# A change to a kernel

A Trainium2 kernel in Tile for eight cores. Each change is traced through the code before it is run; then its result is given, and at the end why.

## The inputs

From the reference program:

~~~python
D_MODEL = 1024
BATCH = 1
SEQ = 2048
DEPTH = 1
GRID_W = 64
CTX_LEN = 256
N_MIXERS = 3
N_ATTN_LAYERS = len(range(0, DEPTH, N_MIXERS))
N_LRU_LAYERS = len(range(1, DEPTH, N_MIXERS))
N_CONV_LAYERS = len(range(2, DEPTH, N_MIXERS))
HEAD_DIM = 64
N_HEADS = D_MODEL // HEAD_DIM
N_KV_HEADS = 4
GROUP = N_HEADS // N_KV_HEADS
WINDOW = 128
BLOCK = 128
ROPE_BASE = 10000.0
D_RNN = D_MODEL
LRU_BLOCK_W = 256
N_LRU_BLOCKS = D_RNN // LRU_BLOCK_W
LRU_CONV_W = 4
LRU_CONV_PAD = (LRU_CONV_W // 2, LRU_CONV_W - 1 - LRU_CONV_W // 2)
LRU_C = 8.0
CONV_K = 31
CONV_PAD = (CONV_K // 2, CONV_K // 2)
N_EXPERTS = 16
D_FF_EXPERT = 2 * D_MODEL
EC_CAPACITY_FACTOR = 2
DEEPNORM_ALPHA = (2 * DEPTH) ** 0.25
DEEPNORM_BETA = (8 * DEPTH) ** -0.25
LN_EPS = 1e-5
NEG_INF = -1e30
kernel_name = "hybrid_interleaved_diffusion_trunk"
~~~

The reference program's inputs, by name, type and shape, before any split over the cores:

~~~text
x: bfloat16 [1, 2048, 1024]
c: bfloat16 [1, 1024]
ctx: bfloat16 [1, 256, 1024]
c_ctx: bfloat16 [1024]
ada_w: bfloat16 [1, 1024, 6144]
ada_b: bfloat16 [1, 6144]
ln1_g: bfloat16 [1, 1024]
ln1_b: bfloat16 [1, 1024]
ln2_g: bfloat16 [1, 1024]
ln2_b: bfloat16 [1, 1024]
attn_w_qkv: bfloat16 [1, 1024, 1536]
attn_sink: bfloat16 [1, 16]
attn_w_o: bfloat16 [1, 1024, 1024]
lru_w_in: bfloat16 [0, 1024, 2048]
lru_conv_w: bfloat16 [0, 4, 1024]
lru_conv_b: bfloat16 [0, 1024]
lru_gate_a_w: bfloat16 [0, 2, 4, 256, 256]
lru_gate_a_b: bfloat16 [0, 2, 1024]
lru_gate_x_w: bfloat16 [0, 2, 4, 256, 256]
lru_gate_x_b: bfloat16 [0, 2, 1024]
lru_lambda: bfloat16 [0, 2, 1024]
lru_w_out: bfloat16 [0, 1024, 1024]
conv_w_in: bfloat16 [0, 1024, 2048]
conv_b_in: bfloat16 [0, 2048]
conv_dw_w: bfloat16 [0, 31, 1024]
conv_dw_b: bfloat16 [0, 1024]
conv_ln_g: bfloat16 [0, 1024]
conv_ln_b: bfloat16 [0, 1024]
conv_w_out: bfloat16 [0, 1024, 1024]
conv_b_out: bfloat16 [0, 1024]
moe_router: bfloat16 [1, 1024, 16]
moe_w1: bfloat16 [1, 16, 1024, 2048]
moe_w3: bfloat16 [1, 16, 1024, 2048]
moe_w2: bfloat16 [1, 16, 2048, 1024]
~~~

## The kernel

This version passes the check below. Parts that the changes do not touch are left out, as marked.

~~~python
import contextlib
import numpy as np
import concourse.bass as bass
from concourse import mybir
from concourse.replica_groups import get_cc_xor_peer_info
BF = mybir.dt.bfloat16
F32 = mybir.dt.float32
U32 = mybir.dt.uint32
I32 = mybir.dt.int32
ALU = mybir.AluOpType
ACT = mybir.ActivationFunctionType
AX = mybir.AxisListType
ET = mybir.EngineType
ALL = [list(range(8))]
MESH = ("core_a", "core_b", "hbm")
ALPHA = 2.0 ** 0.25
EPS = 1e-5
CAP = 256
NREF = 4
WD = 1024
PIECES = [(0, 256), (256, 512), (512, 832), (832, 1024)]
def input_shard_spec():
    return {
        "moe_w1": (None, MESH, None, None),
        "moe_w3": (None, MESH, None, None),
        "moe_w2": (None, MESH, None, None),
    }
def _bf(a):
    import ml_dtypes
    return np.ascontiguousarray(a.astype(ml_dtypes.bfloat16))
def _rope_table():
    n = np.arange(2048)
    inv = 10000.0 ** (-np.arange(16, dtype=np.float64) / 16)
    ang = np.concatenate([(n // 64)[:, None] * inv, (n % 64)[:, None] * inv], axis=-1)
    c, s = np.cos(ang), np.sin(ang)
    return np.concatenate([c, c, -s, s], axis=-1).astype(np.float32)
def _mask_table():
    m = np.zeros((16, 128, 640), np.float32)
    q = np.arange(128)[:, None]
    k = np.arange(128)[None, :]
    for b in range(16):
        m[b, :, 256:384] = np.where((k >= q) & (b > 0), 0, -1e30)
        m[b, :, 512:640] = np.where((k <= q) & (b < 15), 0, -1e30)
    return _bf(m.reshape(2048, 640))
def _consts_bf():
    p = np.arange(128)
    ident = np.eye(128)
    ones = np.ones((128, 128))
    tri = (p[:, None] < p[None, :]).astype(np.float32)
    iota = np.broadcast_to(p + 1, (128, 128))
    blk = (p[:, None] // 64 == p[None, :] // 64).astype(np.float32)
    e6 = (p[:, None] // 3 == p[None, :] // 64).astype(np.float32)
    pcol = np.broadcast_to(p[:, None], (128, 32))
    g = np.arange(16)
    gcol = np.broadcast_to((((g % 2) * 8 + g // 2) * 128)[None, :, None], (128, 16, 2)).reshape(128, 32)
    return _bf(np.concatenate([ident, ones, tri, iota, blk, e6, pcol, gcol], axis=1))
def _consts_f32():
    p = np.arange(128)
    j = p % 64
    thr0 = np.where(j == 0, 0.0, 2.0 ** (j - 64.0))
    sel2 = np.stack([p == 0, p == 64], axis=1)
    mask2 = np.stack([p < 64, p >= 64], axis=1)
    return np.ascontiguousarray(
        np.concatenate([np.ones((128, 128)), sel2, j[:, None], thr0[:, None], mask2], axis=1).astype(np.float32)
    )
def kernel(tc, ins, outs):
    nc = tc.nc
    out = outs[0]
    V, S, G, PE = nc.vector, nc.scalar, nc.gpsimd, nc.tensor
# ... lines 70 to 80 left out
    def after(later, earlier):
        tc.add_manual_dep(
            later.ins, earlier.ins.name,
            mybir.DependencyInfo(mybir.DependencyClass.Sync, mybir.DependencyReason.DATA), reason="after",
        )
    def order(later, earlier):
        tc.add_manual_dep(
            later.ins, earlier.ins.name,
            mybir.DependencyInfo(mybir.DependencyClass.NoSync, mybir.DependencyReason.DATA), reason="order",
        )
    with (
        tc.tile_pool(name="keep", bufs=1) as keep,
        tc.tile_pool(name="wts", bufs=6) as wpool,
        tc.tile_pool(name="dr", bufs=1, space=bass.MemoryType.DRAM) as dram,
    ):
        cb = keep.tile([128, 832], BF, name="cb")
        cf = keep.tile([128, 134], F32, name="cf")
        ident, ones, tri, iota, blk = (cb[:, i * 128:(i + 1) * 128] for i in range(5))
        e6 = cb[0:6, 640:768]
        agd = dram.tile([2048, 1024], BF, name="agd")
        dense = [dram.tile([2048, b_ - a_], BF, name="dense%d" % i) for i, (a_, b_) in enumerate(PIECES)]
        rows_d = dram.tile([8, 512], F32, name="rows_d")
        vcd = dram.tile([256, 260], BF, name="vcd")
        rr1 = keep.tile([128, 2, 1024], F32, name="rr1")
        mvk = keep.tile([128, 2, 2], F32, name="mvk")
        rsk = keep.tile([128, 2], F32, name="rsk")
        g2r = keep.tile([128, 1024], F32, name="g2r")
        l1g = keep.tile([128, 1024], BF, name="l1g")
        l1b = keep.tile([128, 1024], BF, name="l1b")
        l2g = keep.tile([128, 1024], BF, name="l2g")
        l2b = keep.tile([128, 1024], BF, name="l2b")
        x2 = keep.tile([128, 2, 1024], BF, name="x2")
        aff = keep.tile([128, 8, 2, 2], F32, name="aff")
        a48 = keep.tile([128, 2, 16, 3], BF, name="a48")
        ares = keep.tile([128, 2, 2, 16], F32, name="ares")
        hb = keep.tile([48, 2, 128], BF, name="hb")
        rt = keep.tile([128, 8, 16], BF, name="rt")
        zt = keep.tile([128, 512], BF, name="zt")
        vals = keep.tile([128, 16, 2], F32, name="vals")
        hv = keep.tile([6, 8, 256], BF, name="hv")
        pw = keep.tile([128, 1], F32, name="pw")
        A2 = keep.tile([128, 1024], F32, name="A2")
        B2 = keep.tile([128, 1024], F32, name="B2")
        t2s = [keep.tile([128, 512], F32, name="t2%d" % i) for i in range(2)]
        nmr = keep.tile([128, 1], F32, name="nmr")
        def load_expert(e):
            lst, dm = {}, []
            for c in range(4):
                for nm in ("moe_w1", "moe_w3"):
                    t = wpool.tile([128, 8, 512], BF, name="wt", tag="wt")
# ... lines 131 to 134 left out
            for c in range(4):
                t = wpool.tile([128, 4, 1024], BF, name="wt", tag="wt")
# ... lines 137 to 141 left out
        with (
            tc.tile_pool(name="att", bufs=1) as at,
            tc.tile_pool(name="attw", bufs=2) as aw,
            tc.tile_pool(name="attw3", bufs=4) as aw3,
            tc.tile_pool(name="psS", bufs=2, space=bass.MemoryType.PSUM) as psS,
            tc.tile_pool(name="psP", bufs=2, space=bass.MemoryType.PSUM) as psP,
            tc.tile_pool(name="psO", bufs=2, space=bass.MemoryType.PSUM) as psO,
            contextlib.ExitStack() as es_,
            contextlib.ExitStack() as xs_,
        ):
            ea = es_.enter_context(tc.tile_pool(name="early", bufs=1))
            ew = es_.enter_context(tc.tile_pool(name="earlyw", bufs=2))
            crow = ea.tile([18, 128], BF, name="crow")
# ... lines 155 to 157 left out
            adaw1 = ea.tile([128, 8, 2, 128], BF, name="adaw1")
            nc.sync.dma_start(out=crow[16:18, :], in_=ins["ada_b"][0:1, bass.ds(pid * 256, 256)].rearrange("o (m f) -> (o m) f", m=2))
            nc.sync.dma_start(out=adaw1[:].rearrange("p k m f -> p k (m f)"), in_=ins["ada_w"][0][:, bass.ds(pid * 256, 256)].rearrange("(k p) f -> p k f", p=128))
            xt = at.tile([128, 2, 1024], BF, name="xt")
            xc = ea.tile([32, 1024], BF, name="xc")
            nc.sync.dma_start(out=xt[:], in_=x[bass.ds(off_own, 256), :].rearrange("(a p) d -> p a d", p=128))
            nc.sync.dma_start(out=xc[:], in_=ctx[bass.ds(pid * 32, 32), :])
            wqt = [wpool.tile([128, 8, 512], BF, name="wt", tag="wt") for _ in range(3)]
# ... lines 166 to 168 left out
            def warm(rhs, n, pool=psP, tag="pt", behind=None):
                wps = pool.tile([128, 512], F32, name="wps", tag=tag)
                for i in range(n):
                    w_i = PE.matmul(wps[:, 0:rhs.shape[-1]], zt[:, 0:128], rhs, start=True, stop=True)
                    if i == 0 and behind is not None:
                        order(w_i, behind)
            warm(zt[:], 6)
            G.memset(pw[:], -0.5)
            qz = at.tile([128, 2, 16, 128], BF, name="qz")
            G.memset(qz[:], 0.0)
            vO = at.tile([128, 2, 4, 65], BF, name="vO")
            vcx = ea.tile([32, 4, 65], BF, name="vcx")
            G.memset(vO[:, :, :, 64:65], 1.0)
            G.memset(vcx[:, :, 64:65], 1.0)
            modA = keep.tile([128, 2, 8, 2], F32, name="modA")
            cps = psO.tile([128, 18], BF, name="cps", tag="op")
            PE.transpose(cps[:], crow[:], ident[0:18, 0:18])
            ccol = ea.tile([128, 18], F32, name="ccol")
            V.tensor_copy(ccol[:], cps[:])
            th = ea.tile([128, 16], F32, name="th")
            S.activation(th[:], ccol[:, 0:16], ACT.Tanh, scale=0.5)
            V.tensor_scalar(th[:], th[:], 0.5, 0.5, op0=ALU.mult, op1=ALU.add)
            scol = ea.tile([128, 2, 8], BF, name="scol")
            V.tensor_mul(scol[:].rearrange("p c k -> p (c k)"), th[:], ccol[:, 0:16])
            warm(adaw1[:, 0:2].rearrange("p k m f -> p (k m f)"), 3)
            mps = psO.tile([128, 2, 2], F32, name="mps", tag="op")
# ... lines 195 to 197 left out
            mym = ea.tile([128, 2, 2], F32, name="mym")
            mym_i = V.tensor_tensor(mym[:], mps[:], ccol[:, 16:18].unsqueeze(2).to_broadcast([128, 2, 2]), op=ALU.add)
            tps = []
            for kk in range(2):
                tp = psP.tile([128, 4, 256], BF, name="tp", tag="pt")
                for k in range(4):
                    for t in range(2):
                        PE.transpose(tp[:, k, t * 128:(t + 1) * 128], xt[:, t, (kk * 4 + k) * 128:(kk * 4 + k + 1) * 128], ident)
                tps.append(tp)
            tpc = psO.tile([128, 8, 32], BF, name="tpc", tag="op")
            for k in range(8):
                PE.transpose(tpc[:, k, :], xc[:, k * 128:(k + 1) * 128], ident[0:32, 0:32])
            with tc.collective(replica_groups=ALL, shared_outs=[modA[:]], sems=1) as cc:
                (r,) = cc.sems
# ... lines 212 to 215 left out
            rope = ea.tile([128, 2, 128], F32, name="rope")
# ... lines 217 to 220 left out
            mask = at.tile([128, 2, 640], BF, name="mask")
            nc.sync.dma_start(out=mask[:], in_=d_mask[bass.ds(off_own, 256), :].rearrange("(a p) d -> p a d", p=128))
            brow = ea.tile([4, 128], BF, name="brow")
            orow = ea.tile([4, 128], BF, name="orow")
            bof = ea.tile([4, 128], F32, name="bof")
# ... lines 226 to 228 left out
            idf = ea.tile([128, 128], F32, name="idf")
            G.tensor_copy(idf[:], ident)
            sinkb = at.tile([128, 16], BF, name="sinkb")
            nc.sync.dma_start(out=sinkb[:], in_=ins["attn_sink"][0:1, :].to_broadcast([128, 16]))
            uT = ea.tile([128, 8, 256], BF, name="uT")
            uC = ea.tile([128, 8, 32], BF, name="uC")
            for kk in range(2):
                tp = tps[kk]
                for k in range(4):
                    K_ = kk * 4 + k
# ... lines 239 to 242 left out
            ucm = ea.tile([128, 8, 32], F32, name="ucm")
            V.tensor_tensor(ucm[:], tpc[:], modA[:, 1, :, 1:2].to_broadcast([128, 8, 32]), op=ALU.mult)
            V.tensor_tensor(uC[:], ucm[:], modA[:, 0, :, 1:2].to_broadcast([128, 8, 32]), op=ALU.add)
            kO = at.tile([128, 2, 2, 128], BF, name="kO")
            kH = at.tile([128, 2, 2, 128], BF, name="kH")
            vH = at.tile([128, 2, 4, 65], BF, name="vH")
            kC = at.tile([128, 8, 2, 32], BF, name="kC")
            vC = at.tile([128, 2, 260], BF, name="vC")
            kcx = ea.tile([128, 2, 32], BF, name="kcx")
            def rope_mul(ps3, cosb, s1, s2, nsh):
                ta = ew.tile([128, *nsh, 64], F32, name="ropa", tag="ropa")
                tb = ew.tile([128, *nsh, 64], F32, name="ropb", tag="ropb")
                V.tensor_tensor(ta[:], ps3, cosb, op=ALU.mult)
                V.tensor_tensor(tb[..., 0:32], ps3[..., 32:64], s1, op=ALU.mult)
                V.tensor_tensor(tb[..., 32:64], ps3[..., 0:32], s2, op=ALU.mult)
                return ta, tb
            kv = psS.tile([128, 2, 2, 256], F32, name="kv", tag="sp")
            kr = ea.tile([128, 2, 4, 64], BF, name="kr")
            for w in range(2):
# ... lines 262 to 264 left out
                if w == 0:
# ... lines 266 to 273 left out
                    kcp = psO.tile([128, 2, 32], F32, name="kcp", tag="op")
# ... lines 275 to 279 left out
            vcp = psO.tile([32, 256], F32, name="vcp", tag="op")
# ... lines 281 to 283 left out
            kp = psP.tile([128, 2, 2, 128], BF, name="kp", tag="pt")
            for i in range(2):
                for gp in range(2):
                    PE.transpose(kp[:, i, gp, :], kr[:, i, 2 * gp:2 * gp + 2, :].rearrange("p g d -> p (g d)"), ident)
            kO_i = V.tensor_copy(kO[:], kp[:])
            with tc.collective(replica_groups=ALL, shared_outs=[kC[:], kH[:], vH[:], vcd[:]], sems=3) as cc:
# ... lines 290 to 304 left out
            adaw2 = wpool.tile([128, 8, 512], BF, name="wt", tag="wt")
            after(nc.sync.dma_start(out=adaw2[:], in_=ins["ada_w"][0][:, bass.ds(pid * 512 + 2048, 512)].rearrange("(k p) f -> p k f", p=128)), kO_i)
            wo = at.tile([128, 8, 1024], BF, name="wo")
            wo_i = nc.sync.dma_start(out=wo[:], in_=ins["attn_w_o"][0].rearrange("(k p) f -> p k f", p=128))
            order(wo_i, vc_i)
            v16 = at.tile([16, 128], BF, name="v16")
            for i, nm in enumerate(("ln1_g", "ln1_b")):
# ... lines 312 to 318 left out
            for i_ in sm_i:
                order(i_, wo_i)
            qps = {}
            def qmm(b, h, pool, tag):
                qp = qps[b, h] = pool.tile([128, 512], F32, name="qp", tag=tag)
                for k in range(8):
                    order(PE.matmul(qp[:], uT[:, k, b * 128:b * 128 + 128], wqt[h][:, k, :], start=k == 0, stop=k == 7), kv_last)
            def qrope(b, h):
                ta, tb = rope_mul(
# ... lines 328 to 333 left out
                qr = ew.tile([128, 4, 2, 64], BF, name="qr", tag="qr")
# ... lines 335 to 340 left out
                tq = psP.tile([128, 4, 128], BF, name="tq", tag="pt")
                for i in range(4):
                    PE.transpose(tq[:, i, :], qr[:, i].rearrange("p s d -> p (s d)"), ident)
                V.tensor_copy(qz[0:64, b, h * 8:h * 8 + 4, :], tq[0:64])
                S.copy(qz[64:128, b, h * 8 + 4:h * 8 + 8, :], tq[64:128])
# ... lines 346 to 351 left out
            nsink = at.tile([128, 16], F32, name="nsink")
            G.tensor_scalar(nsink[:], sinkb[:], -1.0, None, op0=ALU.mult)
            g1r = at.tile([128, 1024], F32, name="g1r")
            nms = [aw.tile([128, 16], F32, name="nm", tag="nm") for _ in range(2)]
            obs = [aw.tile([128, 16, 64], BF, name="ob", tag="ob") for _ in range(2)]
            oTs = [aw.tile([128, 8, 128], BF, name="oT", tag="oT") for _ in range(2)]
            ops = {}
            def head(b, h):
                g, hh, gp = h // 4, h % 4, h // 8
                if hh == 0:
                    ops[b, g] = psO.tile([128, 4, 65], F32, name="op", tag="op")
                op = ops[b, g]
                sp = psS.tile([128, 1024], F32, name="sp", tag="sp")
# ... lines 365 to 370 left out
                sm = aw3.tile([128, 640], F32, name="sm", tag="sm")
# ... lines 372 to 375 left out
                p = aw3.tile([128, 640], BF, name="p", tag="p")
                S.activation(p[:], sm[:], ACT.Exp, bias=nms[b][:, h:h + 1], scale=-1.0)
                pt = psP.tile([128, 5, 128], BF, name="pt", tag="pt")
                for j in range(5):
                    PE.transpose(pt[:, j, :], p[:, j * 128:(j + 1) * 128], ident)
                pT = aw3.tile([128, 5, 128], BF, name="pT", tag="pT")
                if h % 2 == 0:
# ... lines 383 to 389 left out
            def finish(b, g):
                op, hs = ops[b, g], slice(g * 4, g * 4 + 4)
                es = aw.tile([128, 4], F32, name="es", tag="es")
                V.tensor_tensor(es[:], nms[b][:, hs], nsink[:, hs], op=ALU.subtract)
                S.activation(es[:], es[:], ACT.Exp)
                V.tensor_tensor(es[:], es[:], op[:, :, 64], op=ALU.add)
                V.reciprocal(es[:], es[:])
                V.tensor_tensor(obs[b][:, hs, :], op[:, :, 0:64], es[:].unsqueeze(2).to_broadcast([128, 4, 64]), op=ALU.mult)
                tq = psP.tile([128, 2, 128], BF, name="tq", tag="pt")
                for j in range(2):
                    PE.transpose(tq[:, j, :], obs[b][:, g * 4 + 2 * j:g * 4 + 2 * j + 2, :].rearrange("p a d -> p (a d)"), ident)
                S.copy(oTs[b][:, g * 2:g * 2 + 2, :], tq[:])
            sts = [aw.tile([128, 4, 6], F32, name="st", tag="st") for _ in range(2)]
            HALF = (slice(0, 512), slice(512, 1024))
            def proj(b, sl, yp, k0, k1):
                for k in range(k0, k1):
                    PE.matmul(yp, oTs[b][:, k, :], wo[:, k, sl], start=k == 0, stop=k == 7)
            def resid(b, i, sl, yp):
                V.scalar_tensor_tensor(rr1[:, b, sl], xt[:, b, sl], ALPHA, yp, op0=ALU.mult, op1=ALU.add)
                V.bn_stats(sts[b][:, i, :], rr1[:, b, sl])
            def stats(b):
                mv, rstd = mvk[:, b, :], rsk[:, b:b + 1]
                V.bn_aggr(mv, sts[b][:, 0:4 - 2 * b].rearrange("p a b -> p (a b)"))
                ve = aw.tile([128, 1], F32, name="ve", tag="ve")
                V.tensor_scalar(ve[:], mv[:, 1:2], EPS, None, op0=ALU.add)
                G.tensor_tensor(rstd, ve[:], pw[:], op=ALU.pow)
            def norm(b, n):
                sl, mv, rstd = HALF[n], mvk[:, b, :], rsk[:, b:b + 1]
                t2 = t2s[n]
                if b == 0 or n == 1:
                    if n == b:
                        V.scalar_tensor_tensor(nmr[:], mv[:, 0:1], -1.0, rstd, op0=ALU.mult, op1=ALU.mult)
                    G.tensor_scalar(t2[:], rr1[:, b, sl], rstd, nmr[:], op0=ALU.mult, op1=ALU.add)
                    G.tensor_tensor(t2[:], t2[:], A2[:, sl], op=ALU.mult)
                    G.tensor_tensor(x2[:, b, sl], t2[:], B2[:, sl], op=ALU.add)
                else:
                    order(V.scalar_tensor_tensor(t2[:], rr1[:, b, sl], mv[:, 0:1], A2[:, sl], op0=ALU.subtract, op1=ALU.mult), hb_i[0])
                    V.scalar_tensor_tensor(x2[:, b, sl], t2[:], rstd, B2[:, sl], op0=ALU.mult, op1=ALU.add)
            rhs_ = [aw.tile([128, 1024], BF, name="rh", tag="rh") for _ in range(2)]
            rTs = [aw.tile([128, 8, 128], BF, name="rT", tag="rT") for _ in range(2)]
            def route_cast(b, n):
                (S.copy if b and n == 0 else G.tensor_copy)(rhs_[b][:, HALF[n]], rr1[:, b, HALF[n]])
            def route(b, n, lp):
                xp = psP.tile([128, 4, 128], BF, name="xp", tag="pt")
                for k in range(4):
                    PE.transpose(xp[:, k, :], rhs_[b][:, n * 512 + k * 128:n * 512 + (k + 1) * 128], ident)
                S.copy(rTs[b][:, n * 4:n * 4 + 4, :], xp[:])
                if lp is not None:
                    logits(b, n * 4, n * 4 + 4, lp)
            def logits(b, k0, k1, lp):
                for k in range(k0, k1):
                    for i in range(2):
                        l_i = PE.matmul(lp[:], rTs[b][:, k, :], rr2[:, k, i, 0, :], start=k + i == 0, stop=k + i == 8)
                return l_i
            def route_fin(b, lp):
                E = V
                lu = aw.tile([128, 16], F32, name="lu", tag="lu")
                V.scalar_tensor_tensor(lu[:], c1n[:], mvk[:, b, 0:1], lp[:], op0=ALU.mult, op1=ALU.add)
                V.scalar_tensor_tensor(lu[:], lu[:], rsk[:, b:b + 1], c0[:], op0=ALU.mult, op1=ALU.add)
                lm = aw.tile([128, 1], F32, name="lm", tag="lm")
                V.tensor_reduce(lm[:], lu[:], AX.X, ALU.max, negate=True)
                ls = aw.tile([128, 1], F32, name="ls", tag="ls")
                ex = aw.tile([128, 16], F32, name="ex", tag="ex")
                S.activation(ex[:], lu[:], ACT.Exp, bias=lm[:], accum_out=ls[:])
                V.reciprocal(ls[:], ls[:])
                af = aw.tile([128, 16], F32, name="af", tag="af")
# ... lines 456 to 461 left out
            def route_out(b):
                hp_ = psP.tile([48, 128], BF, name="hp_", tag="pt")
                t_i = PE.transpose(hp_[:], a48[:, b].rearrange("p e c -> p (e c)"), ident)
                hb_i[0] = V.tensor_copy(hb[:, b, :], hp_[:])
                return t_i
            hb_i = [None]
            def route0():
                lp = psP.tile([128, 16], F32, name="lp", tag="pt")
                logits(0, 0, 8, lp)
                route_fin(0, lp)
            def proj0(n):
                sl = slice(n * 256, n * 256 + 256)
                yp = psP.tile([128, 256], F32, name="yp", tag="pt")
                proj(0, sl, yp[:], 0, 8)
                resid(0, n, sl, yp[:])
            wA = {}
            rr2 = at.tile([128, 8, 2, 2, 16], BF, name="rr2")
            c1n = at.tile([128, 16], F32, name="c1n")
            c0 = at.tile([128, 16], F32, name="c0")
            v32 = at.tile([16, 128], F32, name="v32")
            def router_cols():
                vT = psP.tile([128, 16], BF, name="vT", tag="pt")
                PE.transpose(vT[:], v16[:], ident[0:16, 0:16])
                ct = at.tile([128, 4, 8], F32, name="ct")
                V.tensor_copy(ct[:, 0:2].rearrange("p a k -> p (a k)"), vT[:])
                vF = psP.tile([128, 16], F32, name="vF", tag="pt")
# ... lines 488 to 492 left out
                ra = at.tile([128, 8, 2, 16], F32, name="ra")
# ... lines 494 to 497 left out
            def router_consts():
                cp = psP.tile([128, 64], F32, name="cp", tag="pt")
                for k in range(8):
                    PE.matmul(cp[:], ones, rr2[:, k].rearrange("p h a e -> p (h a e)"), start=k == 0, stop=k == 7)
                cs = at.tile([128, 64], F32, name="cs")
                V.tensor_copy(cs[:], cp[:])
                V.scalar_tensor_tensor(c1n[:], cs[:, 0:16], -1.0, cs[:, 32:48], op0=ALU.mult, op1=ALU.subtract)
                V.tensor_tensor(c0[:], cs[:, 16:32], cs[:, 48:64], op=ALU.add)
            def late_rows():
                rp = psO.tile([128, 4], F32, name="rp", tag="op")
# ... lines 508 to 510 left out
                rc = ea.tile([128, 4], F32, name="rc")
                V.tensor_copy(rc[:], rp[:])
                rq = psO.tile([4, 128], F32, name="rq", tag="op")
                PE.matmul(rq[:], rc[:], idf[:], start=True, stop=True)
                mrow = ea.tile([4, 128], F32, name="mrow")
# ... lines 516 to 529 left out
                wA.update(wA_)
                order(wa_i[0], g2_i)
                for nm, t in (("ln2_g", l2g), ("ln2_b", l2b)):
                    nc.sync.dma_start(out=t[:], in_=ins[nm][0:1, :].to_broadcast([128, 1024]))
                for i, (a_, b_) in enumerate(PIECES):
                    dv = dense[i][:].rearrange("(n p) w -> p n w", p=128)
                    for n in range(0, 16, 4):
                        z_ = nc.sync.dma_start(out=dv[:, n:n + 4, :], in_=zt[:, 0:b_ - a_].unsqueeze(1).to_broadcast([128, 4, b_ - a_]))
                        order(z_, wa_i[4])
                order(wa_i[5], z_)
            later = {
                (0, 0): lambda: qrope(1, 0),
# ... lines 542 to 555 left out
            ypb = [psS.tile([128, 512], F32, name="ypb", tag="sp") for _ in range(2)]
# ... lines 557 to 569 left out
            lp1 = psO.tile([128, 16], F32, name="lp", tag="op")
# ... lines 571 to 587 left out
        with tc.tile_pool(name="srch", bufs=2) as sw, tc.tile_pool(name="moe", bufs=1) as mo, tc.tile_pool(name="moew", bufs=2) as mw:
            wB, _ = load_expert(1)
            idx = mo.tile([128, 2, 2], U32, name="idx")
            gate = mo.tile([128, 2, 2], F32, name="gate")
            onesf, sel2, jcol, thr0 = cf[:, 0:128], cf[:, 128:130], cf[:, 130:131], cf[:, 131:132]
            with tc.tile_pool(name="psV", bufs=1, space=bass.MemoryType.PSUM) as psV, tc.tile_pool(
                name="psT", bufs=1, space=bass.MemoryType.PSUM
            ) as psT, tc.tile_pool(name="srch2", bufs=1) as so:
                jd = so.tile([128, WD], BF, name="jd")
                ja = so.tile([128, 2048 - WD], BF, name="ja")
                V.memset(jd[:, 0:1], 0.0)
                S.activation(ja[:, 0:1], pw[:], ACT.Sign)
                vbd = psV.tile([128, 1024], F32, name="vbd")
                vba = psV.tile([128, 1024], F32, name="vba")
# ... lines 602 to 604 left out
                NA = 2048 - WD
                def count(thr, last=False):
                    cd = sw.tile([128, 1], F32, name="cd", tag="cd")
                    ca = sw.tile([128, 1], F32, name="ca", tag="ca")
                    V.tensor_scalar(jd[:], vbd[:], thr, -(CAP - 0.75 - NA / 2.0), op0=ALU.is_ge, op1=ALU.add, accum_out=cd[:])
                    S.activation(ja[:], vba[:], ACT.Sign, bias=thr, scale=-1.0, accum_out=ca[:])
                    ind = sw.tile([128, 1], F32 if last else BF, name="ind", tag="indl" if last else "ind")
                    V.scalar_tensor_tensor(ind[:], ca[:], 0.5, cd[:], op0=ALU.mult, op1=ALU.is_le)
                    if last:
                        ind2 = sw.tile([128, 2], BF, name="ind2", tag="ind2")
                        V.tensor_scalar(ind2[:], cf[:, 132:134], ind[:], None, op0=ALU.mult)
                        n = psT.tile([128, 2], F32, name="n2", tag="n")
                        PE.matmul(n[:], ones, ind2[:], start=True, stop=True)
                        return n
                    n = psT.tile([128, 1], F32, name="n", tag="n")
                    PE.matmul(n[:], blk, ind[:], start=True, stop=True)
                    return n
                n = count(thr0)
                lo = mo.tile([128, 1], F32, name="lo")
                lw = mo.tile([128, 1], F32, name="lw")
                wk = mo.tile([128, NREF], F32, name="wk")
                jw = mo.tile([128, NREF], F32, name="jw")
                lbits = mo.tile([128, 1], I32, name="lbits")
                V.tensor_scalar(lbits[:], n[:], 62.0, 8388608.0, op0=ALU.add, op1=ALU.mult)
                lof = lbits[:].bitcast(F32)
                thr = sw.tile([128, 1], F32, name="thr", tag="thr")
                for s in range(NREF):
                    V.tensor_scalar(wk[:, s:s + 1], lof, 64.0 ** -(s + 1), None, op0=ALU.mult)
                    V.tensor_tensor(jw[:, s:s + 1], wk[:, s:s + 1], jcol, op=ALU.mult)
                    if s == 0:
                        V.scalar_tensor_tensor(lo[:], n[:], 1.5, lof, op0=ALU.is_ge, op1=ALU.mult)
                        V.tensor_tensor(thr[:], lo[:], jw[:, 0:1], op=ALU.add)
                for s in range(NREF):
                    V.tensor_tensor(lw[:], lo[:], wk[:, s:s + 1], op=ALU.subtract)
                    if s + 1 < NREF:
                        base = sw.tile([128, 1], F32, name="base", tag="base")
                        V.tensor_tensor(base[:], lw[:], jw[:, s + 1:s + 2], op=ALU.add)
                    if s + 1 == NREF:
                        l4 = mo.tile([128, 4], F32, name="l4")
                        V.tensor_scalar(l4[:, 0:2], sel2, lw[:], None, op0=ALU.mult)
                        V.tensor_scalar(l4[:, 2:4], sel2, wk[:, s:s + 1], None, op0=ALU.mult)
                        p4 = psT.tile([128, 4], F32, name="p4", tag="pp")
                        PE.matmul(p4[:], onesf, l4[:], start=True, stop=True)
                    n = count(thr[:], s + 1 == NREF)
                    if s + 1 < NREF:
                        thr = sw.tile([128, 1], F32, name="thr", tag="thr")
                        V.scalar_tensor_tensor(thr[:], n[:], wk[:, s:s + 1], base[:], op0=ALU.mult, op1=ALU.add)
                        V.scalar_tensor_tensor(lo[:], n[:], wk[:, s:s + 1], lw[:], op0=ALU.mult, op1=ALU.add)
                b4 = mo.tile([128, 4], F32, name="b4")
                V.tensor_copy(b4[:], p4[:])
                lo2 = mo.tile([128, 2], F32, name="lo2")
                V.tensor_tensor(lo2[:], n[:], b4[:, 2:4], op=ALU.mult)
                V.tensor_tensor(lo2[:], lo2[:], b4[:, 0:2], op=ALU.add)
                sel = mo.tile([128, 16, 2], BF, name="sel")
                V.tensor_tensor(sel[:], vals[:], lo2[:].unsqueeze(1).to_broadcast([128, 16, 2]), op=ALU.is_ge)
                rc = mo.tile([128, 16, 2], BF, name="rc")
                for e in range(2):
                    V.tensor_tensor_scan(rc[:, :, e], cf[:, 0:16], sel[:, :, e], 0.0, op0=ALU.mult, op1=ALU.add)
                pp = psT.tile([128, 2], F32, name="pp", tag="pp")
                PE.matmul(pp[:], tri, rc[:, 15, :], start=True, stop=True)
                pos = mo.tile([128, 16, 2], F32, name="pos")
                for e in range(2):
                    V.scalar_tensor_tensor(pos[:, :, e], rc[:, :, e], pp[:, e:e + 1], sel[:, :, e], op0=ALU.add, op1=ALU.mult)
                hm = mo.tile([128, 16, 2, 2], F32, name="hm")
                V.tensor_scalar(hm[:, :, :, 1], pos[:], 128.5, None, op0=ALU.is_ge)
                pos2 = mo.tile([128, 16, 2], F32, name="pos2")
                V.scalar_tensor_tensor(pos2[:], hm[:, :, :, 1], -128.0, pos[:], op0=ALU.mult, op1=ALU.add)
                info = mo.tile([128, 16, 2, 3, 2], BF, name="info")
                inf2 = mo.tile([128, 16, 2, 3, 2, 2], BF, name="inf2")
                res = mo.tile([128, 2, 16, 2], F32, name="res")
                G.tensor_copy(info[:, :, :, 0, 0], cb[:, 768:800].rearrange("p (g e) -> p g e", e=2))
                G.tensor_copy(info[:, :, :, 1, 0], cb[:, 800:832].rearrange("p (g e) -> p g e", e=2))
                G.memset(info[:, :, :, 2, 0], 0.0)
                G.tensor_copy(info[:, :, :, 0, 1], vals[:])
                G.tensor_tensor(res[:, 0], vals[:], info[:, :, :, 0, 1], op=ALU.subtract)
                G.tensor_copy(info[:, :, :, 1, 1], res[:, 0])
                G.tensor_tensor(info[:, :, :, 2, 1], res[:, 0], info[:, :, :, 1, 1], op=ALU.subtract)
                G.tensor_scalar(hm[:, :, :, 0], hm[:, :, :, 1], -1.0, 1.0, op0=ALU.mult, op1=ALU.add)
                for h in range(2):
                    G.tensor_tensor(
                        inf2[:, :, :, :, h, :].rearrange("p g e c i -> p (g e) c i"),
                        info[:].rearrange("p g e c i -> p (g e) c i"),
                        hm[:, :, :, h].rearrange("p g e -> p (g e)").unsqueeze(2).unsqueeze(3).to_broadcast([128, 32, 3, 2]),
                        op=ALU.mult,
                    )
                oh = [so.tile([128, 16, 128], BF, name="oh%d" % e) for e in range(2)]
                for e in range(2):
                    for g in range(16):
                        (G if e == 0 and g >= 14 else V).tensor_scalar(oh[e][:, g, :], iota, pos2[:, g, e:e + 1], None, op0=ALU.is_equal)
                    if e == 0:
                        ip = psT.tile([128, 2, 2], F32, name="ip", tag="ip")
                        for g in range(16):
                            for c in range(3):
                                ip_i = PE.matmul(
                                    ip[:].rearrange("p h c -> p (h c)"), oh[0][:, g, :], inf2[:, g, 0, c].rearrange("p h i -> p (h i)"),
                                    start=g + c == 0, stop=g + c == 17,
                                )
                        V.tensor_copy(idx[:, 0, :], ip[:, :, 0])
                        V.tensor_copy(gate[:, 0, :], ip[:, :, 1])
                        wps = psT.tile([128, 512], F32, name="wps", tag="pp")
                        for i in range(7):
                            w_i = PE.matmul(wps[:], zt[:, 0:128], zt[:], start=True, stop=True)
                            if i == 0:
                                order(w_i, ip_i)
                    else:
                        ip = psT.tile([128, 3, 2, 2], F32, name="ip", tag="ip")
                        for g in range(16):
                            PE.matmul(
                                ip[:].rearrange("p c h i -> p (c h i)"), oh[1][:, g, :], inf2[:, g, 1].rearrange("p c h i -> p (c h i)"),
                                start=g == 0, stop=g == 15,
                            )
                        ipc = mo.tile([128, 3, 2, 2], F32, name="ipc")
                        V.tensor_copy(ipc[:], ip[:])
                        V.tensor_tensor(ipc[:, 0], ipc[:, 0], ipc[:, 1], op=ALU.add)
                        V.tensor_copy(idx[:, 1, :], ipc[:, 0, :, 0])
                        V.tensor_tensor(gate[:, 1, :], ipc[:, 0, :, 1], ipc[:, 2, :, 1], op=ALU.add)
            with (
                contextlib.ExitStack() as es_,
                tc.tile_pool(name="moe2", bufs=1) as mo2,
                tc.tile_pool(name="psH", bufs=2, space=bass.MemoryType.PSUM) as psH,
                tc.tile_pool(name="psX", bufs=2, space=bass.MemoryType.PSUM) as psX,
                tc.tile_pool(name="psY", bufs=2, space=bass.MemoryType.PSUM) as psY,
            ):
                comb = [mo2.tile([128, 8, 2, b_ - a_], BF, name="comb%d" % i) for i, (a_, b_) in enumerate(PIECES)]
                full = [mo2.tile([128, 8, 1024], BF, name="full%d" % a) for a in range(2)]
                LAST = slice(*PIECES[-1])
                rhl = mo.tile([128, 2, 2, PIECES[-1][1] - PIECES[-1][0]], BF, name="rhl")
                xgs = []
                xgTs = [mo.tile([128, 8, 256], BF, name="xgT%d" % e) for e in range(2)]
                def gather(e):
                    for hf in range(2):
                        xg = mw.tile([128, 1024], BF, name="xg", tag="xg")
                        G.indirect_dma_start(
                            out=xg[:], out_offset=None, in_=agd[:],
                            in_offset=bass.IndirectOffsetOnAxis(ap=idx[:, e, hf:hf + 1], axis=0),
                        )
                        xgs.append(xg)
                def xpose(e, behind=None):
                    for hf in range(2):
                        xp = psX.tile([128, 8, 128], BF, name="xp", tag="xp")
                        for k in range(8):
                            x_i = PE.transpose(xp[:, k, :], xgs[e * 2 + hf][:, k * 128:(k + 1) * 128], ident)
                            if behind is not None:
                                order(x_i, behind)
                        V.tensor_copy(xgTs[e][:, 0:4, hf * 128:(hf + 1) * 128], xp[:, 0:4])
                        S.copy(xgTs[e][:, 4:8, hf * 128:(hf + 1) * 128], xp[:, 4:8])
                gather(0)
                xpose(0)
                gather(1)
                for e in range(2):
                    w = (wA, wB)[e]
                    xgT = xgTs[e]
                    hid = mo.tile([128, 16, 256], BF, name="hid%d" % e)
                    for f in range(16):
                        c, fo = f // 4, (f % 4) * 128
                        hp = psH.tile([128, 2, 256], F32, name="hp", tag="hp")
                        for cs_ in ((slice(0, 128), slice(128, 256)) if (e, f) == (0, 0) else (slice(0, 256),)):
                            for i, nm_ in enumerate(("moe_w1", "moe_w3")):
                                for k in range(8):
                                    mm_i = PE.matmul(hp[:, i, cs_], w[nm_, c][:, k, fo:fo + 128], xgT[:, k, cs_], start=k == 0, stop=k == 7)
                        if (e, f) == (0, 6):
                            xpose(1, mm_i)
                        sl_ = mw.tile([128, 256], F32, name="sl_", tag="sl_")
                        S.activation(sl_[:], hp[:, 0, :], ACT.Silu)
                        hm_i = V.tensor_tensor(hid[:, f, :], hp[:, 1, :], sl_[:], op=ALU.mult)
                        if e == 0 and f in (2, 3):
                            b = f - 2
                            i1 = V.tensor_scalar(rr1[:, b, :], rr1[:, b, :], mvk[:, b, 0:1], rsk[:, b:b + 1], op0=ALU.subtract, op1=ALU.mult)
                            order(i1, hm_i)
                            V.scalar_tensor_tensor(rr1[:, b, :], rr1[:, b, :], ALPHA, l1g[:], op0=ALU.mult, op1=ALU.mult)
                            V.scalar_tensor_tensor(rr1[:, b, :], l1b[:], ALPHA, rr1[:, b, :], op0=ALU.mult, op1=ALU.add)
                        if e == 0 and f in (9, 11):
                            b = (f - 9) // 2
                            i1 = V.tensor_copy(rhl[:, b, 0], rr1[:, b, LAST])
                            order(i1, hm_i)
                            V.tensor_tensor(rhl[:, b, 1], rr1[:, b, LAST], rhl[:, b, 0], op=ALU.subtract)
                    if e == 1:
                        cc = es_.enter_context(tc.collective(replica_groups=ALL, shared_outs=[c_[:] for c_ in comb] + [full[0][:], full[1][:]], sems=16))
                    yt = mo.tile([128, 2, 1024], BF, name="yt%d" % e)
                    for i, (a_, b_) in enumerate(PIECES):
                        W = b_ - a_
                        for a in range(2):
                            yp = psY.tile([128, 512], F32, name="yp", tag="yp")
                            for f in range(16):
                                PE.matmul(yp[:, 0:W], hid[:, f, a * 128:(a + 1) * 128], w["moe_w2", f // 4][:, f % 4, a_:b_], start=f == 0, stop=f == 15)
                            V.scalar_tensor_tensor(yt[:, a, a_:b_], yp[:, 0:W], gate[:, e, a:a + 1], g2r[:, a_:b_], op0=ALU.mult, op1=ALU.mult)
                            kw = dict(compute_op=ALU.add) if e else {}
                            G.indirect_dma_start(
                                out=dense[i][:], out_offset=bass.IndirectOffsetOnAxis(ap=idx[:, e, a:a + 1], axis=0),
                                in_=yt[:, a, a_:b_], in_offset=None, **kw,
                            )
                        if e == 1:
                            cc.remote_dma_broadcast_einops(comb[i][:], dense[i][:], remote_sem=cc.sems[i], rearrange="R (a S p) d -> S p R a d", sizes={"a": 2, "p": 128})
                for i in range(len(PIECES)):
                    cc.wait_inc(cc.sems[i], 16, acquire=[comb[i][:]])
                rr = [rr1[:, a, :] for a in range(2)]
                st = [mo.tile([128, len(PIECES), 6], F32, name="st%d" % a) for a in range(2)]
                xo = [mo.tile([128, 1024], BF, name="xo%d" % a) for a in range(2)]
                mv = [mo.tile([128, 2], F32, name="mv2%d" % a) for a in range(2)]
                rstd = [mo.tile([128, 1], F32, name="rstd2%d" % a) for a in range(2)]
                HV = (slice(0, 512), slice(512, 1024))
                for i, (a_, b_) in enumerate(PIECES[:-1]):
                    W = b_ - a_
                    for a in range(2):
                        fp = psY.tile([128, 512], F32, name="fp", tag="yp")
                        for k in range(8):
                            PE.matmul(fp[:, 0:W], ident, comb[i][:, k, a, :], start=k == 0, stop=k == 7)
                        V.tensor_tensor(rr[a][:, a_:b_], fp[:, 0:W], rr1[:, a, a_:b_], op=ALU.add)
                        V.bn_stats(st[a][:, i, :], rr[a][:, a_:b_])
                fps = []
                W = LAST.stop - LAST.start
                for a in range(2):
                    fp = psY.tile([128, 512], F32, name="fp", tag="yp")
                    fps.append(fp)
                    for q in range(2):
                        PE.matmul(fp[:, 0:W], ident, rhl[:, a, q], start=q == 0, stop=False)
                for a in range(2):
                    for k in range(8):
                        PE.matmul(fps[a][:, 0:W], ident, comb[-1][:, k, a, :], start=False, stop=k == 7)
                    S.copy(rr[a][:, LAST], fps[a][:, 0:W])
                def stat(a):
                    l_ = [
                        V.bn_stats(st[a][:, len(PIECES) - 1, :], fps[a][:, 0:W]),
                        V.bn_aggr(mv[a][:], st[a][:].rearrange("p a b -> p (a b)")),
                        V.tensor_scalar(rstd[a][:], mv[a][:, 1:2], EPS, None, op0=ALU.add),
                    ]
                    G.tensor_tensor(rstd[a][:], rstd[a][:], pw[:], op=ALU.pow)
                    return l_
                def ln(a, c_):
                    return [
                        V.scalar_tensor_tensor(rr[a][:, c_], rr[a][:, c_], mv[a][:, 0:1], l2g[:, c_], op0=ALU.subtract, op1=ALU.mult),
                        V.scalar_tensor_tensor(xo[a][:, c_], rr[a][:, c_], rstd[a][:], l2b[:, c_], op0=ALU.mult, op1=ALU.add),
                    ]
                seq = stat(0) + ln(0, HV[0]) + stat(1) + ln(0, HV[1]) + ln(1, HV[0]) + ln(1, HV[1])
                for i_, j_ in zip(seq[1:], seq):
                    order(i_, j_)
                ov = out[0].rearrange("(r a p) d -> p r a d", p=128, a=2)
                GR = (slice(1, 2), slice(2, 4), slice(4, 8))
                OUTS = [(0, -1), (0, 0), (1, -1), (0, 1), (1, 0), (0, 2), (1, 1), (2, -1), (2, 0), (3, -1), (1, 2), (3, 0), (2, 1), (2, 2), (3, 1), (3, 2)]
                for arm in tc.SwitchCoreId([ET.Pool, ET.SP], n=128):
                    r = arm.logical % 8
                    if r == 0:
                        tot_ = [sum(bin(get_cc_xor_peer_info(arm.logical + k, k).peer_dma_mask).count("1") for k in range(g_.start, g_.stop)) for g_ in GR]
                        for q, g_ in OUTS:
                            a, c_ = q // 2, HV[q % 2]
                            if g_ < 0:
                                nc.sync.dma_start(out=ov[:, 0, a, c_], in_=xo[a][:, c_])
                            else:
                                cc.wait_inc(cc.sems[4 + q * 3 + g_], tot_[g_], acquire=[full[a][:, GR[g_], c_]])
                                nc.sync.dma_start(out=ov[:, GR[g_], a, c_], in_=full[a][:, GR[g_], c_])
                    else:
                        p = get_cc_xor_peer_info(arm.logical, r)
                        for q in range(4):
                            a, c_ = q // 2, HV[q % 2]
                            cc.remote_dma(
                                full[a][:, r, c_], xo[a][:, c_], remote_sem=cc.sems[4 + q * 3 + (r > 1) + (r > 3)],
                                pid=p.peer_pid, routing_id=p.peer_routing_id, dma_engine_mask=p.peer_dma_mask,
                            )
                es_.close()
~~~

## The check

Each version is built for the chip and then run in the instruction-level simulator with its race detector on. The run must end, and the outputs must be finite and agree with the reference within bounds. A version can fail by a data race, a semaphore race, a deadlock, NaN or inf, wrong values, a read of memory that it has not written, or a refusal by the build. The simulator fills memory that was never written with NaN and refuses most reads of bytes that still belong to an earlier tile. Tile gives a tile its slot at its first write; tiles of one tag take their slots in the order in which the code first writes them, while other ready work may be reordered; a deadlock over slots is found when the kernel is built. The race detector takes semaphore waits and drains, with what follows from them, as order. Queue order serves between TensorE's matmuls and transposes, except in the row-tile case below; on another engine it does not order a compute instruction's write after an earlier compute instruction's read, whatever the distance. It also counts as data races, when nothing orders them, two engines on one PSUM bank and 32-partition quadrant, reads included; two matmuls from different row tiles of one tiling mode into one bank and quadrant; and two Pool instructions in which different Q7 cores both read or both write the same 16 partitions, the cores being counted from each operand's start partition. A wait on an engine's compute instruction covers its earlier compute instructions. Most reads of SBUF or PSUM bytes last written under another tensor's name are refused, padding included.

## Change 1, to the kernel above

~~~diff
--- before.py
+++ after.py
@@ -817,30 +817,31 @@
                     fp = psY.tile([128, 512], F32, name="fp", tag="yp")
                     fps.append(fp)
                     for q in range(2):
-                        PE.matmul(fp[:, 0:W], ident, rhl[:, a, q], start=q == 0, stop=False)
+                        pre_i = PE.matmul(fp[:, 0:W], ident, rhl[:, a, q], start=q == 0, stop=False)
                 for a in range(2):
                     for k in range(8):
-                        PE.matmul(fps[a][:, 0:W], ident, comb[-1][:, k, a, :], start=False, stop=k == 7)
+                        mm_i = PE.matmul(fps[a][:, 0:W], ident, comb[-1][:, k, a, :], start=False, stop=k == 7)
+                        order(mm_i, pre_i)
+                    pre_i = mm_i
                     S.copy(rr[a][:, LAST], fps[a][:, 0:W])
                 def stat(a):
                     l_ = [
                         V.bn_stats(st[a][:, len(PIECES) - 1, :], fps[a][:, 0:W]),
                         V.bn_aggr(mv[a][:], st[a][:].rearrange("p a b -> p (a b)")),
-                        V.tensor_scalar(rstd[a][:], mv[a][:, 1:2], EPS, None, op0=ALU.add),
                     ]
-                    G.tensor_tensor(rstd[a][:], rstd[a][:], pw[:], op=ALU.pow)
+                    G.tensor_scalar(rstd[a][:], mv[a][:, 1:2], EPS, -0.5, op0=ALU.add, op1=ALU.pow)
                     return l_
                 def ln(a, c_):
                     return [
                         V.scalar_tensor_tensor(rr[a][:, c_], rr[a][:, c_], mv[a][:, 0:1], l2g[:, c_], op0=ALU.subtract, op1=ALU.mult),
                         V.scalar_tensor_tensor(xo[a][:, c_], rr[a][:, c_], rstd[a][:], l2b[:, c_], op0=ALU.mult, op1=ALU.add),
                     ]
-                seq = stat(0) + ln(0, HV[0]) + stat(1) + ln(0, HV[1]) + ln(1, HV[0]) + ln(1, HV[1])
+                seq = stat(0) + stat(1) + ln(0, HV[0]) + ln(0, HV[1]) + ln(1, HV[0]) + ln(1, HV[1])
                 for i_, j_ in zip(seq[1:], seq):
                     order(i_, j_)
                 ov = out[0].rearrange("(r a p) d -> p r a d", p=128, a=2)
                 GR = (slice(1, 2), slice(2, 4), slice(4, 8))
-                OUTS = [(0, -1), (0, 0), (1, -1), (0, 1), (1, 0), (0, 2), (1, 1), (2, -1), (2, 0), (3, -1), (1, 2), (3, 0), (2, 1), (2, 2), (3, 1), (3, 2)]
+                OUTS = [(0, -1), (1, -1), (0, 0), (0, 1), (1, 0), (0, 2), (1, 1), (2, -1), (2, 0), (3, -1), (1, 2), (3, 0), (2, 1), (2, 2), (3, 1), (3, 2)]
                 for arm in tc.SwitchCoreId([ET.Pool, ET.SP], n=128):
                     r = arm.logical % 8
                     if r == 0:
~~~

### Trace

1. The diff, in order.
   - Prefetch matmuls: the result of `PE.matmul(fp..., rhl[:, a, q], ...)` is kept as `pre_i`. Operands unchanged; tag `yp` of `psY`.
   - Last-piece matmuls: each result is kept as `mm_i` with `order(mm_i, pre_i)`, and `pre_i = mm_i` follows each `a`. Buffers `comb[-1]` and `fps`.
   - `stat`: the VectorE `tensor_scalar` adding `EPS` and the Pool `tensor_tensor` pow are replaced by one Pool `tensor_scalar` from `mv[a][:, 1:2]` to `rstd[a]`, `[128,1]` fp32. The list `l_` shrinks from three to two.
   - `seq`: `stat(1)` moves ahead of `ln(0, HV[0])`.
   - `OUTS`: `(1, -1)` moves from third to second.
   No pool, shape, semaphore index or increment is altered.

2. PE order edges, by hand. The prefetch loop issues a=0 q=0, a=0 q=1, a=1 q=0, a=1 q=1, so on exit `pre_i` is a=1, q=1. For a=0, k=0..7 each gets an edge from that matmul. Then `pre_i` is a=0 k=7, and a=1 k=0..7 each gets an edge from it. All edges point from earlier code to later code on one engine. The resulting order is four prefetches, eight for a=0, eight for a=1, which is the order already written. The edges are NoSync, so they add no semaphore wait.

3. Could the edge from a=1's prefetch to a=0's matmuls close a slot cycle? `psY` has two slots of `[128,512]` fp32, 2 KiB each, one bank per tile. The loop over `PIECES[:-1]` writes six `fp` tiles: 256, 256 and 320 columns, two halves each. With two slots, the seventh tile, `fps[0]`, takes the slot of the fifth (piece 2, a=0) and the eighth, `fps[1]`, takes that of the sixth (piece 2, a=1). Each is released when `V.tensor_tensor(rr[a][:, a_:b_], fp[:, 0:W], ...)` has read it. Those reads need `comb[2]`, which arrives by `cc.sems[2]`, and nothing in the final matmuls. `fps[1]` therefore does not need `fps[0]` released, and no cycle forms.

4. Could the accumulation be disturbed? Two groups are open at once, with `start=True` only at q=0. The Trainium skill's PSUM page says a first-flagged matmul clears bits over the whole bank on the quadrants written. `fps[0]` and `fps[1]` are in two different banks, so a=1's q=0 cannot clear a=0's bits. The group for a=0 is q=0 start, q=1, k=0..6, then k=7 stop: ten matmuls into columns 0 to 191, W = 1024-832 = 192. Same for a=1. The sums are unchanged.

5. Name reuse. `mm_i` was last set in the expert loop and its only other use is `xpose(1, mm_i)` at (0, 6), which is called eagerly. No lambda reads it later. `pre_i` is bound before the first `order` that reads it.

6. The new Pool instruction: `G.tensor_scalar(rstd[a][:], mv[a][:, 1:2], EPS, -0.5, op0=ALU.add, op1=ALU.pow)`. Per partition this is (var + 1e-5) raised to -0.5. The old pair computed var + 1e-5, then raised it to `pw`, which `G.memset(pw[:], -0.5)` fills. The value is the same. Both operands are SBUF tiles from `mo`; the skill's prohibition on Pool concerns PSUM, and none is touched.

7. Is this form legal on Pool? Two-operation `tensor_scalar` with immediates already runs there: `G.tensor_scalar(hm[:, :, :, 0], ..., -1.0, 1.0, op0=ALU.mult, op1=ALU.add)`. Pow runs there through `tensor_tensor`. Pow as the second operation of a `tensor_scalar` is new in the printed code, and the Trainium skill does not say whether it is allowed. The printed code shows both ingredients on this engine and nothing that excludes the combination; a small risk of a refusal remains.

8. Who writes and reads around it? `mv[a]` is written whole, two columns, by `V.bn_aggr`. Pool reads column 1; VectorE reads column 0 as a pointer scalar in `ln`. The Pool read waits for `bn_aggr` through the tracked read-after-write. `rstd[a]` now has one writer, Pool, covering all `[128,1]`, and its readers are the second instructions of `ln(a, ...)`, traced after. Is `rstd[a]` read before it is written? Both `stat` calls run before any `ln` in the Python expression, so the write is traced first. The removed VectorE write took its write-after-write wait along; the instruction it protected is gone too.
   On the Pool queue its new neighbours are the two `rstd` computations, on separate tiles. Their outputs do not overlap, and every core keeps its own 16 partitions of full-height operands starting at partition 0.

9. `seq` by hand. The lists have 2+2+2+2+2+2 = 12 entries: bn_stats0, bn_aggr0, bn_stats1, bn_aggr1, then eight `ln` instructions. Each edge goes from an entry to its successor in emission order, so the chain is acyclic. Does bn_stats1 wait on something behind `ln(0)`? It reads `fps[1]`, whose matmuls depend on `rhl`, `comb[-1]` and PE order only. It also shares the bank with `S.copy(rr[1][:, LAST], fps[1][:, 0:W])`, traced earlier; Tile serializes a same-bank pair of two engines. ScalarE's copy depends on the matmuls and on older readers of `rr1`, not on `ln`.

10. Does the move alter what `bn_aggr` or `ln` reads? `stat(1)` writes `st[1]` slot 3 and `mv[1]`; `ln(0, ...)` modifies `rr[0]` only. `st[0]` slots 0..2 come from the piece loop and slot 3 from `stat(0)`, all before any in-place write of `rr[0]`. `ln(0, HV[1])` covers columns 512..1023, including 832..1023 written by `S.copy`, a tracked cross-engine dependency.

11. `OUTS`. The new list begins (0,-1), (1,-1), (0,0), (0,1), (1,0) and still holds sixteen pairs: q=0..3, each with -1, 0, 1, 2 once. The index 4+q*3+g spans 4 at (0,0), 8 at (1,1), and 15 at (3,2), below `sems=16`. Every semaphore is waited on once with the same `tot_[g_]`; the senders' `4 + q * 3 + (r > 1) + (r > 3)` is unchanged.
    Could the earlier (1,-1) block for ever? It stores `xo[0][:, HV[1]]`, produced by `ln(0, HV[1])` on the local VectorE, which waits on nothing SP does later. Remote cores send without waiting for SP of core 0. The early store writes `ov[:, 0, 0, HV[1]]`, disjoint from every other destination.

12. Weighing. The riskiest new access is Pool's read of `mv[a]` with its direct write of `rstd[a]`; the tracked dependencies from `bn_aggr` and into `ln`'s second instruction close it. The slot question for `fps` closes on the release by piece 2's additions. What is left is the unproved legality of pow in that Pool form, judged unlikely to fail. The forecast is that the version passes.

Verdict before the run: it passes the check (chance of passing: 88 in 100).

### Result

The version was refused by the build.

~~~text
AssertionError: tensor_scalar on nc.gpsimd: op0=add and op1=pow must each be one of bypass, add, subtract, mult, max, min, is_equal, is_gt, is_ge, is_le, is_lt, the Pool engine's TENSOR_SCALAR op set (neuron-cc: NCC_IXCG966 "Instruction engine check failed (Pool)"; a bit-vector op pair is a Vector-engine-only form there, NCC_IBIR766). not_equal and the bit-vector ops run on nc.vector.tensor_scalar; divide, pow, mod and abs_max on neither engine's tensor_scalar
~~~

## Trying a fix

Step 7 left this open: it noted that pow as `op1` of a Pool `tensor_scalar` was new in the printed code and kept a small risk of refusal. The message settles it: op0=add is in the Pool set, op1=pow is not, and `nc.vector` does not take pow there either. Pool's `tensor_tensor` with `pw` remains the proven form.

~~~diff
--- before.py
+++ after.py
@@ -830,5 +830,6 @@
                         V.bn_aggr(mv[a][:], st[a][:].rearrange("p a b -> p (a b)")),
                     ]
-                    G.tensor_scalar(rstd[a][:], mv[a][:, 1:2], EPS, -0.5, op0=ALU.add, op1=ALU.pow)
+                    G.tensor_scalar(rstd[a][:], mv[a][:, 1:2], EPS, None, op0=ALU.add)
+                    G.tensor_tensor(rstd[a][:], rstd[a][:], pw[:], op=ALU.pow)
                     return l_
                 def ln(a, c_):
~~~

Add alone is in the Pool set, and the pow returns to the `tensor_tensor` that already passes with `pw`. The rest of the change stays: `l_` keeps two entries and VectorE keeps no EPS addition. New is a Pool write of `rstd[a]` followed by a Pool read and rewrite of it; Tile tracks both, and the `[128, 1]` operands start at partition 0, so each core keeps its partitions. The remaining risk is a fault in the reordering that the refusal hid. Chance of passing: 88 in 100.

The patched version passed the check.

The run confirms that the build accepts a Pool `tensor_scalar` with add alone, and that the patched version passes with the matmul edges, the moved `stat(1)` and the new `OUTS` in place; it was not run on a chip. The patch cures the fault. It gives up only the fusion into one instruction: the addition of `EPS` stays on Pool. The printed code shows no other place to mend.

## Why change 1 failed

The rule is that an operation has to be in the set of the instruction form that carries it, on the engine that runs it, and it comes from the build's message. Before the change, `V.tensor_scalar` carried only the addition of `EPS` in `stat`, and the power ran in `G.tensor_tensor`, whose exponent is the tile filled by `G.memset(pw[:], -0.5)`.

On a chip. The build refuses this version, so no program exists and nothing reaches a chip.

The trace in hindsight. Step 7 asked the right question and weighed it wrongly: it left only a small risk of a refusal, and step 12 carried that into a forecast of a pass. "Nothing that excludes the combination" stood for permission.

The printed code gave a hint. A constant exponent of -0.5 is kept as a whole tile `pw`, and both printed powers, in `stats` and in `stat` before the change, run `tensor_tensor` with `op=ALU.pow` after a separate `V.tensor_scalar` add. Every `G.tensor_scalar` printed in the kernel above uses only mult, add or is_equal. That detour suggests that the scalar form lacks pow, though only the message states the set.

Step 9's count of twelve holds for the failing and the patched version alike, since neither puts a Pool instruction into `l_`. Its "only" for the matmuls of `fps[1]` is too narrow: they also wait for the slot that step 3 traces, which does not depend on `ln`. Step 10's "modifies `rr[0]` only" leaves out `xo[0]`, which `ln(0, ...)` also writes and which `stat(1)` does not touch. Step 10's "before any in-place write of `rr[0]`" holds only for the writes by `ln`, since the piece loop's additions already write `rr1` in place. The closures in steps 2 to 5, 10 and 11 agree with the passing run.

To carry over. When a change puts an operation into another instruction form or on another engine, check it against the set of that form on that engine; pow in Pool's `tensor_tensor` does not license it in `tensor_scalar`.
